# A change to a kernel

A Trainium2 kernel in Tile. Each change is traced through the code before it is run; then its result is given, and at the end why.

## The inputs

From the reference program:

~~~python
D_MODEL = 1024
BATCH = 1
SEQ = 256
DEPTH = 2
PLE_DIM = 256
N_EVEN = (DEPTH + 1) // 2
N_ODD = DEPTH // 2
DA_HEADS = 4
DA_HEAD_DIM = 64
DA_V_DIM = 2 * DA_HEAD_DIM
DA_QK_WIDTH = DA_HEADS * 2 * DA_HEAD_DIM
DA_WIDTH = DA_HEADS * DA_V_DIM
ROPE_THETA = 500000.0
ROT_DIM = DA_HEAD_DIM // 4
Q_BLOCK = 128
SC_WIDTH = 512
SC_WIDTH_CONV = 3
EVEN_IN_WIDTH = 3 * DA_QK_WIDTH // 2 * 2 // 2 * 0 + DA_QK_WIDTH * 2 + DA_WIDTH + 3 * SC_WIDTH
GM_WIDTH = D_MODEL
GM_GROUPS = 8
GM_GROUP_CH = GM_WIDTH // GM_GROUPS
GM_CHUNK = 128
D_FF = 2816
N_EXPERTS = 8
TOP_K = 2
MOE_BLOCK = 256
RMS_EPS = 1e-6
LN_EPS = 1e-5
HEAD_DIM = 64
D_MIX = D_MODEL
N_MIXERS = 4
N_GROUP_HEADS = D_MIX // (N_MIXERS * HEAD_DIM)
QB = 128
NEG = -1e30
TINY = 1e-30
BIG = 1e9
SWA_HEADS = N_GROUP_HEADS
SWA_KV_HEADS = 2
SWA_WINDOW = 128
MLA_HEADS = N_GROUP_HEADS
MLA_Q_RANK = 3 * D_MODEL // 16
MLA_KV_RANK = D_MODEL // 8
MLA_NOPE = 64
MLA_ROPE = 32
MLA_V = 64
ROPE_THETA_2 = 10000.0
NSA_CMP_LEN = 32
def setup_inputs(seed=0):
    out = dict(first_inputs(seed))
    for name, value in second_inputs(seed + 1).items():
        if name != "x":
            out[name + "_2"] = value
    return out
def setup_inputs(seed=0):
    import zlib
    import numpy as np
    out = dict(_drawn_inputs(seed))
    spreads = {}
    factors = {'ln_ple': 3.44,
     'c_ln_b': 4.944,
     'norm_mix_g_2': 8.0,
     'norm_mlp_g_2': 4.542,
     'b_ada_2': 2.674,
     'swa_sinks_2': 28.112,
     'mla_q_norm_g_2': 8.0,
     'mla_kv_norm_g_2': 8.0,
     'nsa_cmp_pos_k_2': 8.0,
     'nsa_cmp_pos_v_2': 31.15,
     'nsa_cmp_k_w1_2': 4.334,
     'nsa_cmp_k_w2_2': 4.198,
     'final_norm_g_2': 8.293}
    for name, (base, spread) in spreads.items():
        noise = np.random.default_rng([zlib.crc32(name.encode()), seed]).standard_normal(out[name].shape)
        drawn = base * np.exp(spread * noise) if base else spread * noise
        out[name] = jnp.asarray(drawn.astype(out[name].dtype))
    for name, factor in factors.items():
        out[name] = (out[name] * factor).astype(out[name].dtype)
    return out
~~~

## The kernel

This version passes the check below. Parts that the changes do not touch are left out, as marked.

~~~python
import contextlib
import math
import concourse.bass as bass
import concourse.tile as tile
from concourse import mybir
F32 = mybir.dt.float32
F32R = mybir.dt.float32r
BF = mybir.dt.bfloat16
I32 = mybir.dt.int32
U32 = mybir.dt.uint32
AF = mybir.ActivationFunctionType
OP = mybir.AluOpType
AX = mybir.AxisListType
# ... lines 14 to 16 left out
KD = 8
# ... lines 18 to 39 left out
class Prog:
    def __init__(self, tc, a, st, look=2, raw=3, dbg=None):
        self.tc, self.nc, self.a, self.st = tc, tc.nc, a, st
# ... lines 43 to 46 left out
        self.adas = iter(())
    def pool(self, name, bufs=1, **k):
        return self.st.enter_context(self.tc.tile_pool(name=name, bufs=bufs, **k))
    def big(self, name, shape, dt=F32):
        return self.p8.tile(shape, dt, tag="B8", name=name)
    def psum(self, tag, name, shape=(128, 512), dt=F32):
        if tag not in self.banks:
            tag = "ac"
        pool = self.pm if tag in ("mm", "st") else self.pp
        return pool.tile(list(shape), dt, tag=tag, name=name, bufs=self.banks[tag])
    def mm(self, name, shape=(128, 512), dt=F32):
        return self.psum("mm", name, shape, dt)
    def ac(self, name, shape=(128, 512), dt=F32):
        return self.psum("ac", name, shape, dt)
# ... lines 61 to 63 left out
    def add(self, gen, name=""):
        if name:
            self.live.add(name)
            def named():
                yield from gen
# ... lines 69 to 93 left out
    def plan(self):
        a = self.a
        ch = []
        def cols(key, w, c0, n=256):
            ch.append((key, [128, KD, n], [(slice(0, n), w[:, c0:c0 + n].rearrange("(k p) n -> p k n", p=128))]))
        def pack(key, w, parts):
            o, segs = 0, []
            for c0, n in parts:
                segs.append((slice(o, o + n), w[:, c0:c0 + n].rearrange("(k p) n -> p k n", p=128)))
                o += n
            ch.append((key, [128, KD, o], segs))
        def rows(key, w, r0, n=256):
            ch.append((key, [128, n // 128, w.shape[1]],
                       [(slice(0, w.shape[1]), w[r0:r0 + n, :].rearrange("(k p) n -> p k n", p=128))]))
# ... lines 108 to 114 left out
        for f in range(12):
# ... lines 116 to 118 left out
            if f > 0:
                rows(("f2", f - 1), a["ffn_w2"][0], 256 * (f - 1))
        rows(("pple", 0), a["ple_proj"][0], 0)
# ... lines 122 to 128 left out
        for n in range(len(steps) + 1):
            if n < len(steps):
                e, f = steps[n]
                for nm, w in (("m1", a["moe_w1"][0, e]), ("m3", a["moe_w3"][0, e])):
                    if f < 5:
                        for h in range(2):
                            ch.append(((nm, e, f, h), [128, 4, 512],
                                       [(slice(0, 512), w[512 * h:512 * h + 512, 512 * f:512 * f + 512]
# ... lines 137 to 139 left out
            if n:
                e, f = steps[n - 1]
                for h in range(2 if f < 5 else 1):
                    rows(("m2", e, f, h), a["moe_w2"][0, e], 512 * f + 256 * h)
        rows(("pple", 1), a["ple_proj"][1], 0)
        for i in range(4):
            cols(("gple", 1, i), a["ple_gate"][1], 256 * i)
        for l in range(2):
# ... lines 148 to 159 left out
            for f in range(17):
                if f < 16:
                    cols(("up", l, f), a["w_up_2"][l], 256 * f)
                if f > 0:
                    rows(("dn", l, f - 1), a["w_down_2"][l], 256 * (f - 1))
# ... lines 165 to 167 left out
    def _load(self):
# ... lines 169 to 171 left out
        for i in range(2):
            t = self.p_raw.tile([128, n, shape[2]], F32, tag="raw", name=f"raw{self.i_load}{i}")
            for sl, src in segs:
                self.nc.sync.dma_start(t[:, :, sl], src[:, n * i:n * i + n])
# ... lines 176 to 178 left out
    def _split(self):
# ... lines 180 to 182 left out
        for raw in self.raws.pop(i):
            hi = self.p_hi.tile(raw.shape, F32R, tag="hi", name=f"hi{i}")
            lo = self.p_lo.tile(raw.shape, F32R, tag="lo", name=f"lo{i}")
            nc.scalar.activation(hi, raw, AF.Copy)
# ... lines 187 to 208 left out
    def hilo(self, hi, lo, src):
        self.nc.scalar.activation(hi, src, AF.Copy)
        self.nc.vector.tensor_sub(lo, src, hi.bitcast(F32))
# ... lines 212 to 224 left out
    def mmT(self, ps, w, x, j, nk=KD, start=True, m=128):
# ... lines 226 to 234 left out
    def mmX(self, ps, x, w, tb, c0=0, nc_=256):
# ... lines 236 to 239 left out
        t = slice(128 * tb, 128 * tb + 128)
        for k in range(KD):
            for p, q in ((xhi, whi), (xhi, wlo), (xlo, whi)):
                nc.tensor.matmul(ps, p[:, k, t], q[:, k, c0:c0 + nc_], start=n == 0, stop=n == 3 * KD - 1,
                                 skip_group_check=True)
                n += 1
    def xt(self, name, n=T):
        return self.p_x.tile([128, KD, n], F32R, tag="X", name=name)
    def begin_x(self, g, sh=None, g2=None):
# ... lines 249 to 254 left out
        if g2 is not None:
            gg = self.p_s.tile([128, KD], F32, tag="gg", name="gg", bufs=1)
# ... lines 257 to 259 left out
    def prep(self, i):
# ... lines 261 to 269 left out
        for n in range(1 if g2 is None else 2):
            sq = (self.p_ph if n else self.p_s).tile([128, 2, T], F32, tag=f"sq{n}", name="sq", bufs=3)
# ... lines 272 to 289 left out
    def get_r(self):
        nc = self.nc
        ssq = self.psum("st", "ssq", (128, 2, 2))
        for n, sq in enumerate(self.sqs):
            for b in range(2):
                nc.tensor.matmul(ssq[:, n, b:b + 1], sq[:, 128 * b:128 * b + 128], self.ones[:, 0:1],
# ... lines 296 to 311 left out
    def spread(self, rc):
        nc = self.nc
        dg = self.p_s.tile([128, 2, 128], F32, tag="diag", name="diag")
        ps = self.psum("st", "rsp", (128, T))
        for b in range(2):
            nc.vector.tensor_scalar(dg[:, b], self.ident, rc[:, b:b + 1], None, op0=OP.mult)
            nc.tensor.matmul(ps[:, 128 * b:128 * b + 128], self.ones, dg[:, b], start=True, stop=True)
        r = self.p_s.tile([128, T], F32, tag="nr", name="nr", bufs=2)
        nc.scalar.activation(r, ps, AF.Copy)
        return r
    def scaled(self, out, ps):
        self.nc.vector.tensor_mul(out, ps, self.r[:, None, :].to_broadcast([128, 2, T]))
    def finish(self, i, ps, gate=None):
        nc = self.nc
        h = self.hT[:, 2 * i:2 * i + 2]
        if gate is None:
            nc.vector.tensor_add(h, h, ps)
        else:
            for j in range(2):
                nc.vector.scalar_tensor_tensor(h[:, j], ps[:, j], gate[:, 2 * i + j:2 * i + j + 1], h[:, j],
                                               op0=OP.mult, op1=OP.add)
        self.prep(i)
    def outproj(self, keys, x, nxt, gate=None):
        for i in range(4):
            w = self.get(keys[i])
            if i == 0:
                self.begin_x(*nxt)
            ps = self.mm("op", (128, 2, T))
            for j in range(2):
                self.mmT(ps[:, j], w, x, 128 * j)
            self.finish(i, ps, gate)
            self.tick(pump=i < 3)
    def ffn(self, nf, up, dkey, nxt, gate=None):
        acc = [self.ac(f"y{i}", (128, 2, T)) for i in range(4)]
        G = {}
        def down(f):
            whi, wlo = self.get(dkey(f))
            ghi, glo = G.pop(f)
            last = f == nf - 1
            if last:
                self.begin_x(*nxt())
            for dt in range(KD):
                ps = acc[dt // 2][:, dt % 2]
                n = 0
                for k in range(2):
                    for p, q in ((whi, ghi), (whi, glo), (wlo, ghi)):
                        self.nc.tensor.matmul(ps, p[:, k, 128 * dt:128 * dt + 128], q[:, k, :],
                                              start=f == 0 and n == 0 and dt % 2 == 0, stop=last and n == 5,
                                              skip_group_check=True)
                        n += 1
                if last and dt % 2:
# ... lines 363 to 369 stand in the diff
                self.tick(pump=f < nf - 1)
        down(nf - 1)
    def gtiles(self):
        ghi = self.p_ph.tile([128, 2, T], F32R, tag="ghi", name="ghi", bufs=2)
        glo = self.p_ph.tile([128, 2, T], F32R, tag="glo", name="glo", bufs=2)
        return ghi, glo
    def setup(self):
        nc, a = self.nc, self.a
        self.p_c = self.pool("const")
        self.p_raw = self.pool("raw", 2 * self.nraw)
        self.p_hi = self.pool("hi", 2 * self.look + 2)
        self.p_lo = self.pool("lo", 2 * self.look + 2)
        self.p_s = self.pool("small", 2)
        self.p_x = self.pool("x", 4)
        self.pm = self.pool("pm", 1, space=PSUM)
    def setup2(self):
        nc, a, c = self.nc, self.a, self.p_c
        xt = self.big("xt", [128, 2, D])
        for q in range(2):
            nc.sync.dma_start(xt[:, :, 512 * q:512 * q + 512],
                              a["x"][0, :, 512 * q:512 * q + 512].rearrange("(b p) d -> p b d", p=128))
        lm = self.p_ph.tile([16, 128], F32, name="lm")
        src = a["ln_mix"]
        nc.scalar.dma_start(lm, bass.AP(tensor=src.tensor, offset=src.offset, ap=[[128, 16], [1, 128]]))
        self.svo = {"ln_mix": 0}
        self.fill()
        jp = self.p_ph.tile([128, 128], F32, name="jp")
        nc.gpsimd.iota(jp, pattern=[[-1, 128]], base=0, channel_multiplier=1, allow_small_or_imprecise_dtypes=True)
        self.ident = c.tile([128, 128], F32, name="ident")
        nc.vector.tensor_scalar(self.ident, jp, 0.0, None, op0=OP.is_equal)
        self.identr = c.tile([128, 128], F32R, name="identr")
        nc.vector.tensor_scalar(self.identr, jp, 0.0, None, op0=OP.is_equal)
        self.ones = c.tile([128, 128], F32, name="ones")
        nc.vector.memset(self.ones, 1.0)
        self.eps_rms = c.tile([128, 1], F32, name="eps_rms")
        nc.vector.memset(self.eps_rms, RMS_EPS)
        self.eps_ln = c.tile([128, 1], F32, name="eps_ln")
        nc.vector.memset(self.eps_ln, LN_EPS)
        self.hT = c.tile([128, KD, T], F32, name="hT")
        ps = self.ac("lmT", (128, 16))
        nc.tensor.transpose(ps, lm, self.ident[:16, :16])
        self.sv = c.tile([128, 224], F32, name="svT_sb")
        nc.vector.tensor_copy(self.sv[:, 0:16], ps)
        self.begin_x(self.col("ln_mix", 0))
        for i in range(4):
            ps = self.ac("xT", (128, 2, T))
            for j in range(2):
                for b in range(2):
                    nc.tensor.transpose(ps[:, j, 128 * b:128 * b + 128],
                                        xt[:, b, 128 * (2 * i + j):128 * (2 * i + j) + 128], self.ident)
            nc.vector.tensor_copy(self.hT[:, 2 * i:2 * i + 2], ps)
            self.prep(i)
        self.pump()
    def vectors(self):
        nc, a = self.nc, self.a
# ... lines 425 to 432 stand in the diff
            nc.sync.dma_start(sv[o:o + n, :], src)
            self.svo[nm] = 16 + o
            o += n
        for nm in ("mla_q_norm_g_2", "mla_kv_norm_g_2"):
            src = a[nm]
            self.svo[nm] = 16 + o
            for l in range(2):
                for d in range(0, src.shape[1], 128):
                    n = min(128, src.shape[1] - d)
                    nc.sync.dma_start(sv[o:o + 1, 0:n], src[l:l + 1, d:d + n])
                    o += 1
        bv = self.p_ph.tile([96, 128], F32, name="bv")
        src = a["b_ada_2"]
        nc.sync.dma_start(bv, bass.AP(tensor=src.tensor, offset=src.offset, ap=[[128, 96], [1, 128]]))
        ps = self.ac("svT", (128, 208))
        nc.tensor.transpose(ps[:, :112], sv, self.ident[:112, :112])
        nc.tensor.transpose(ps[:, 112:208], bv, self.ident[:96, :96])
        nc.vector.tensor_copy(self.sv[:, 16:224], ps)
        self.bada = self.sv[:, 128:224]
    def tables(self):
        nc, c = self.nc, self.p_c
        dn = c.tile([128, 384], F32, name="dn")
        nc.gpsimd.iota(dn[:, :128], pattern=[[-1, 128]], base=0, channel_multiplier=1,
                       allow_small_or_imprecise_dtypes=True)
        nc.gpsimd.iota(dn[:, 128:], pattern=[[-1, 256]], base=128, channel_multiplier=1,
                       allow_small_or_imprecise_dtypes=True)
        self.dn = dn
        self.mb = c.tile([128, 384], F32, name="mb")
        nc.vector.tensor_scalar(self.mb, dn, 0.0, -BIG, op0=OP.is_lt, op1=OP.mult)
        nc.vector.tensor_sub(dn, dn, self.mb)
    def col(self, nm, l=0, n=8):
        o = self.svo[nm] + l * n
        return self.sv[:, o:o + n]
    def late_consts(self):
        nc, c = self.nc, self.p_c
        self.dsw = c.tile([128, 384], F32, name="dsw")
        nc.vector.tensor_scalar(self.dsw, self.dn, 128.0, BIG, op0=OP.is_ge, op1=OP.mult)
        nc.vector.tensor_add(self.dsw, self.dsw, self.dn)
        self.dcm = c.tile([128, 2, 16], F32, name="dcm")
        nc.gpsimd.iota(self.dcm, pattern=[[128, 2], [-16, 16]], base=-31, channel_multiplier=1,
                       allow_small_or_imprecise_dtypes=True)
        t = c.tile([128, 2, 16], F32, name="dcm_t")
        nc.vector.tensor_scalar(t, self.dcm, 0.0, BIG, op0=OP.is_lt, op1=OP.mult)
        self.cval = c.tile([128, 2], F32, name="cval")
        nc.vector.tensor_scalar(self.cval, self.dcm[:, :, 0], 0.0, None, op0=OP.is_ge)
        nc.vector.tensor_add(self.dcm, self.dcm, t)
        self.sinks = c.tile([128, 8], F32, name="sinks")
        s = self.a["swa_sinks_2"]
        nc.scalar.dma_start(self.sinks, bass.AP(tensor=s.tensor, offset=s.offset, ap=[[0, 128], [1, 8]]))
        pi = c.tile([128, 2], F32, name="posb")
        nc.gpsimd.iota(pi, pattern=[[128, 2]], base=0, channel_multiplier=1, allow_small_or_imprecise_dtypes=True)
        self.ropeB = self.rope_tables(pi, FREQ_B, "B")
    def rope_tables(self, pos, freqs, nm):
        nc, c = self.nc, self.p_c
# ... lines 487 to 500 left out
        for cc in (c1, c2, c3):
            nc.vector.scalar_tensor_tensor(ang, k, -cc, ang, op0=OP.mult, op1=OP.add)
# ... lines 503 to 511 left out
        nc.vector.tensor_mul(cos, cos, cos)
        nc.vector.tensor_scalar(cos, cos, -2.0, 1.0, op0=OP.mult, op1=OP.add)
        return cos, sin
    def rope(self, t1, t2, cos, sin, shape, pool, nm):
        nc = self.nc
        u = [pool.tile(list(shape), F32, tag=f"{nm}{i}", name=f"{nm}{i}") for i in range(4)]
        nc.vector.tensor_mul(u[0], t1, cos)
        nc.vector.tensor_mul(u[1], t2, sin)
        nc.vector.tensor_mul(u[2], t2, cos)
        nc.vector.tensor_mul(u[3], t1, sin)
        nc.vector.tensor_sub(t1, u[0], u[1])
        nc.vector.tensor_add(t2, u[2], u[3])
    def ple_proj(self, l):
        nc, a = self.nc, self.a
        pt, hi, lo = self.pt
        w = self.get(("pple", l))
        ps = self.ac("pT", (128, 2, T))
        for k in range(2):
            for b in range(2):
                nc.tensor.transpose(ps[:, k, 128 * b:128 * b + 128], pt[:, b, 128 * k:128 * k + 128], self.ident)
        self.hilo(hi, lo, ps)
        pp = self.big("pp", [128, KD, T])
        for i in range(4):
            ps = self.ac("pps", (128, 2, T))
            for j in range(2):
                self.mmT(ps[:, j], w, (hi, lo), 128 * (2 * i + j), nk=2)
            self.nc.scalar.activation(pp[:, 2 * i:2 * i + 2], ps, AF.Copy)
        return pp
    def ple(self, l, nxt):
        nc = self.nc
        p = self.p_ph
        pt = p.tile([128, 2, T], F32, name="pt")
        nc.scalar.dma_start(pt, self.a["p"][l, 0].rearrange("(b q) e -> q b e", q=128))
        self.pt = (pt, p.tile([128, 2, T], F32R, name="pThi"), p.tile([128, 2, T], F32R, name="pTlo"))
        pp = self.ple_proj(l)
        x = self.nx[0:2]
        for i in range(4):
            w = self.get(("gple", l, i))
            ps = self.mm("pg", (128, 2, T))
            for j in range(2):
                self.mmT(ps[:, j], w, x, 128 * j)
            if i == 0:
                self.begin_x(*nxt)
            sg = self.p_ph.tile([128, 2, T], F32, tag="sg", name="sg", bufs=2)
            self.scaled(sg, ps)
            nc.scalar.activation(sg, sg, AF.Sigmoid)
            nc.vector.tensor_mul(sg, sg, pp[:, 2 * i:2 * i + 2])
            h = self.hT[:, 2 * i:2 * i + 2]
            nc.vector.tensor_add(h, h, sg)
            self.prep(i)
            self.mods()
# ... lines 563 to 599 stand in the diff
    def da_mixer(self):
        nc, a = self.nc, self.a
        p = self.p_ph
        posi = p.tile([128, 2], I32, name="posi")
        nc.scalar.dma_start(posi, a["positions"].rearrange("o (b p) -> p (o b)", p=128))
        posf = p.tile([128, 2], F32, name="posf")
        lpt = p.tile([128, 4, 64], F32, name="lpt")
        s = a["a_lambda"]
        nc.scalar.dma_start(lpt, bass.AP(tensor=s.tensor, offset=s.offset, ap=[[0, 128], [64, 4], [1, 64]]))
        lpp = p.tile([128, 2, 64], F32, name="lpp")
        lsum = p.tile([128, 2], F32, name="lsum")
        cw = p.tile([128, 4, 3], F32, name="cw")
        nc.scalar.dma_start(cw, a["a_conv_w"][0].rearrange("(c p) w -> p c w", p=128))
        zc = p.tile([128, 4, T + 2], F32, name="zc")
        nc.gpsimd.memset(zc[:, :, 0:2], 0.0)
        qp = self.big("qp", [128, 4, 2, T])
        nc.gpsimd.memset(qp[64:128, :, 0], 0.0)
        nc.gpsimd.memset(qp[0:64, :, 1], 0.0)
        kT = p.tile([128, 4, T], F32, name="kT")
        v = p.tile([128, 2, 512], F32, name="v")
        x = self.nx[0:2]
        qk = self.big("qk", [128, 2, 1024])
        xhi, xlo = self.xt("ahi"), self.xt("alo")
        oA = {}
        for i in range(6):
            w = self.get(("ain", i))
            ps = self.mm("qkv", (128, 2, 256))
            for tb in range(2):
                self.mmX(ps[:, tb], x, w, tb)
            for tb in range(2):
                o = qk[:, tb, 256 * i:256 * i + 256] if i < 4 else v[:, tb, 256 * (i - 4):256 * (i - 3)]
                nc.scalar.activation(o, ps[:, tb], AF.Identity, scale=self.rc[:, tb:tb + 1])
            if i == 0:
                self.da_tables(posi, posf, lpt, lpp, lsum)
            if i == 1:
                self.vectors()
            if i == 3:
                cos, sin = self.ropeA
                qv = qk.rearrange("p b (h d) -> p b h d", d=64)
                cb = cos[:, :, None, :].to_broadcast([128, 2, 16, 8])
                sb = sin[:, :, None, :].to_broadcast([128, 2, 16, 8])
                self.rope(qv[:, :, :, 0:8], qv[:, :, :, 8:16], cb, sb, (128, 2, 16, 8), p, "ra")
            self.tick()
        def trans(h):
            ps = self.ac("qkT", (128, 512))
            for c0 in (0, 512):
                for b in range(2):
                    nc.tensor.transpose(ps[:, c0 // 2 + 128 * b:c0 // 2 + 128 * b + 128],
                                        qk[:, b, c0 + 128 * h:c0 + 128 * h + 128], self.ident)
            nc.scalar.activation(qp[0:64, h, 0], ps[0:64, 0:256], AF.Copy)
            nc.scalar.activation(qp[64:128, h, 1], ps[64:128, 0:256], AF.Copy)
# ... lines 651 to 654 left out
        nc.vector.tensor_scalar(self.subg, self.col("a_subln", 0, 1), 1.0 - (0.8 - 0.6 * math.exp(0.0)), None,
# ... lines 656 to 662 left out
        for n, i in enumerate((8, 10, 9, 11, 6, 7)):
# ... lines 664 to 668 left out
            if i in (8, 9):
                csb = p.tile([128, 2, T], F32, tag="csb", name="csb")
                nc.vector.tensor_mul(csb, ps, self.r2[:, None, :].to_broadcast([128, 2, T]))
# ... lines 672 to 686 left out
    def da_norm(self, i, oA, xhi, xlo):
        nc, p = self.nc, self.p_ph
        while len([h for h in oA if h // 2 == i]) < 2:
            yield
# ... lines 691 to 698 left out
        yield
        ps = self.ac("onT", (128, 2, T))
        for h in (0, 1):
            o = oA[2 * i + h]
            for b in range(2):
                nc.vector.tensor_scalar(o[:, b], o[:, b], r[:, 2 * h + b:2 * h + b + 1], None, op0=OP.mult)
                nc.tensor.transpose(ps[:, h, 128 * b:128 * b + 128], o[:, b], self.ident)
        sl = slice(2 * i, 2 * i + 2)
# ... lines 707 to 709 left out
    def da_tables(self, posi, posf, lpt, lpp, lsum):
        nc, p = self.nc, self.p_ph
# ... lines 712 to 714 left out
        nc.vector.tensor_reduce(lsum, lpp, axis=AX.X, op=OP.add)
# ... lines 716 to 726 left out
    def softmax(self, s, nm, e, sm, sink=None):
        nc = self.nc
        nc.vector.tensor_reduce(nm[:, 0:1], s[:, 0:128], axis=AX.X, op=OP.max, negate=sink is None)
        nc.vector.tensor_reduce(nm[:, 1:2], s[:, 128:384], axis=AX.X, op=OP.max, negate=sink is None)
# ... lines 731 to 734 left out
    def ptrans(self, e, nm):
        nc = self.nc
        ps = self.psum("pT", "pTp", (128, 384))
        for i, (c, o) in enumerate(((0, 0), (128, 128), (256, 256))):
            nc.tensor.transpose(ps[:, o:o + 128], e[:, c:c + 128], self.ident)
# ... lines 740 to 744 left out
    def da_head(self, h, qp, kT, v, oA):
        nc, p = self.nc, self.p_ph
        S = []
        for c in range(2):
            ps = self.psum("S", "S", (128, 384))
            self.scores(ps, qp[:, h, c], kT[:, h])
            S.append(ps)
        yield
        E = []
        sm = p.tile([128, 2, 2], F32, tag="sm", name="sm", bufs=4)
        nm = p.tile([128, 2, 2], F32, tag="nm", name="nm", bufs=4)
# ... lines 756 to 760 left out
        yield
        nc.vector.reciprocal(sm, sm)
        nc.vector.tensor_scalar(sm[:, 1], sm[:, 1], self.nlam, None, op0=OP.mult)
        for b, sl in ((0, slice(0, 128)), (1, slice(128, 384))):
# ... lines 765 to 767 left out
        yield
        ps = self.ptrans(E[0], "w")
        pt = p.tile([128, 384], F32, tag="pt", name="pt", bufs=2)
        nc.scalar.activation(pt, ps, AF.Copy)
        yield
        o = self.psum("oT", "oT", (128, 2, 128))
        hs = slice(128 * h, 128 * h + 128)
# ... lines 775 to 778 left out
        nc.scalar.activation(oA[h], o, AF.Copy)
    def gm_consts(self):
        nc, a = self.nc, self.a
        p = self.p_ph
# ... lines 783 to 786 left out
        nc.vector.tensor_mul(ws, ws, tri[:, None, :].to_broadcast([128, 8, 128]))
        self.wsT = p.tile([128, 8, 128], F32, name="wsT")
        for i in range(2):
            ps = self.ac("wsT", (128, 4, 128))
            for j in range(4):
                nc.tensor.transpose(ps[:, j], ws[:, 4 * i + j], self.ident)
# ... lines 793 to 801 left out
    def gm_mixer(self):
        nc = self.nc
        p = self.p_ph
        x = self.nx[0:2]
        v = self.big("gv", [128, 2, 1024])
        u = self.big("gu", [128, KD, T])
        xhi, xlo = self.xt("ghi8"), self.xt("glo8")
        sums = p.tile([128, 2, 4], F32, name="lns")
        for i in range(4):
# ... lines 811 to 819 left out
            self.mods()
            self.tick()
        def ln():
            mu = p.tile([128, 2], F32, name="lnmu")
            nc.vector.tensor_reduce(mu, sums, axis=AX.X, op=OP.add)
# ... lines 825 to 831 left out
            yield
            for tb in range(2):
# ... lines 834 to 836 left out
                yield
# ... lines 838 to 847 left out
        for i in range(4):
# ... lines 849 to 855 left out
            nc.vector.tensor_add(t, ps, self.cbs.rearrange("p (g s) -> p g s", s=128)[:, 2 * i:2 * i + 2, None, :]
                                 .to_broadcast([128, 2, 2, 128]))
# ... lines 858 to 861 left out
    def moe(self, nxt):
        nc, a = self.nc, self.a
        p = self.p_ph
        rw = p.tile([128, KD, NE], F32, name="rw")
        nc.scalar.dma_start(rw, a["router_w"][0].rearrange("(k p) e -> p k e", p=128))
        rwh = p.tile([128, KD, NE], F32R, name="rwh")
        rwl = p.tile([128, KD, NE], F32R, name="rwl")
# ... lines 869 to 879 left out
        nc.scalar.activation(lgs, lg, AF.Copy)
        lp = self.ac("lg", (128, 2, NE))
        for b in range(2):
            nc.tensor.transpose(lp[:, b], lgs[:, 128 * b:128 * b + 128], self.ident[:NE, :NE])
# ... lines 884 to 887 left out
        for s in range(2):
            for b in range(2):
                for q in range(2):
# ... lines 891 to 895 left out
                    if q:
                        nc.scalar.activation(o, ps.bitcast(F32), AF.Copy)
# ... lines 898 to 924 left out
        nc.vector.tensor_reduce(cnt, rk[:, 2], axis=AX.X, op=OP.max)
# ... lines 926 to 939 left out
        self.hilo(ghl[:, :, :, 2], ghl[:, :, :, 3], self.rc[:, :, None].to_broadcast([128, 2, NE]))
# ... lines 941 to 951 left out
        def slotsT(S, ST, gs):
# ... lines 953 to 963 left out
            nc.vector.tensor_reduce(gs, pg, axis=AX.X, op=OP.add)
# ... lines 965 to 968 left out
        def gather(pair):
            if pair % 2:
                g = [self.big("xgh", [128, KD, 2, 128], F32R), self.big("xgl", [128, KD, 2, 128], F32R)]
            else:
                g = [self.xt(n).rearrange("p k (e t) -> p k e t", e=2) for n in ("xgh", "xgl")]
            for s in range(2):
                for i in range(4):
# ... lines 976 to 982 left out
                    if i % 2:
                        nc.scalar.activation(o, ps, AF.Copy)
                    else:
                        nc.vector.tensor_copy(o, ps)
                    yield
# ... lines 988 to 992 left out
        def up(e, f, prev):
# ... lines 994 to 1013 left out
            nc.scalar.activation(t[:, :n], H[0][:, :n], AF.Silu, scale=gs[:, e, 1:2])
# ... lines 1015 to 1017 left out
        def gtrans(e, f):
            nf = 4 if f < 5 else 2
            t = G.pop((e, f))
            ps = self.psum("gT", "gTp", (128, 4, 128))
            for j in range(nf):
                nc.tensor.transpose(ps[:, j], t[:, 128 * j:128 * j + 128], self.ident)
            hi = p.tile([128, 4, 128], F32R, tag="gth", name="gth", bufs=2)
            lo = p.tile([128, 4, 128], F32R, tag="gtl", name="gtl", bufs=2)
            self.hilo(hi[:, :nf], lo[:, :nf], ps[:, :nf])
            GT[e, f] = hi, lo
        def down(e, f):
            nf = 4 if f < 5 else 2
            hi, lo = GT.pop((e, f))
            if f == 0:
                Y[e] = [self.psum("Y", "Y0", (128, 512)), self.psum("Y", "Y1", (128, 512))]
            for h in range(nf // 2):
# ... lines 1034 to 1042 left out
        def combine(e):
# ... lines 1044 to 1046 left out
            for q in range(2):
                sl = slice(512 * q, 512 * q + 512)
# ... lines 1049 to 1051 left out
            yield
            for i in range(4):
# ... lines 1054 to 1064 left out
                yield
# ... lines 1066 to 1079 left out
    def moe_rest(self, xtk, S0, ST0, gs0, cni, rks, slots, slotsT):
        nc, a, tc = self.nc, self.a, self.tc
        p = self.p_ph
        n = nc.values_load(cni[0:1, 0:1], min_val=0, max_val=T)
        with tc.If(n > 128):
# ... lines 1085 to 1089 left out
            xg = p.tile([128, KD, 128], F32, tag="yl", name="xg2", bufs=1)
            W = [self.big("w20", [128, 2048]), self.big("w21", [128, 2048])]
            P = [self.ac("P20"), self.ac("P21")]
            Y = [self.psum("Y", "Y20"), self.psum("Y", "Y21")]
# ... lines 1094 to 1099 left out
            for e in range(NE):
# ... lines 1101 to 1110 left out
                for f in range(11):
                    for ps, nm in zip(H, ("moe_w1", "moe_w3")):
                        w = W[nw % 2].rearrange("p (k n) -> p k n", k=KD)
# ... lines 1114 to 1116 left out
                        for k in range(KD):
                            nc.tensor.matmul(ps, xg[:, k], w[:, k], start=k == 0, stop=k == KD - 1)
                    nc.scalar.activation(t, H[0], AF.Silu, scale=gs[:, e, 1:2])
                    nc.vector.scalar_tensor_tensor(t, H[1], gs[:, e, 1:2], t, op0=OP.mult, op1=OP.mult)
                    for j in range(2):
                        nc.tensor.transpose(gT[:, j], t[:, 128 * j:128 * j + 128], self.ident)
# ... lines 1123 to 1142 left out
    def small_weights(self, l):
        nc, a = self.nc, self.a
        p = self.p_ph
        s = {}
        def ld(nm, shape, src):
            t = p.tile(shape, F32, name=f"{nm}")
            nc.scalar.dma_start(t, src)
# ... lines 1150 to 1157 left out
    def group(self, ps, w, x, c0, m, bias, half=None):
        nc = self.nc
        self.mmT(ps[:m, :T + 2], w, x, c0, m=m)
        t = self.p_ph.tile([128, T], F32, tag="zt", name="zt", bufs=3)
# ... lines 1162 to 1164 left out
    def mix2(self, l):
        nc = self.nc
        p = self.p_ph
# ... lines 1168 to 1172 left out
        def col():
            self.nb += 1
            return bias[:, self.nb - 1:self.nb]
        def groups(key, *ms):
# ... lines 1177 to 1179 left out
            for m in ms:
                ps = self.mm("zp", (128, T + 2))
                b = col()
# ... lines 1183 to 1188 left out
        def put(out, tb, rows=slice(0, 128), scale=1.0, cols=slice(0, T), b=None):
            t, b0 = tb
            nc.scalar.activation(out, t[rows, cols], AF.Identity, bias=(b0 if b is None else b)[rows], scale=scale)
        def transposed(z, m, out, row0=0):
            ps = self.ac("zT", (128, 2, 128))
            for b in range(2):
                nc.tensor.transpose(ps[:, b, :m], z[row0:row0 + m, 128 * b:128 * b + 128],
                                    self.ident[row0:row0 + m, row0:row0 + m])
            nc.vector.tensor_copy(out, ps[:, :, :m])
        def values(nm, tb, m=128):
# ... lines 1199 to 1201 left out
            yield o
            transposed(z, m, o)
        zq0, zkv = groups("c0", 128, 128)
# ... lines 1205 to 1208 left out
        z1, zsv = groups("c1", 108, 128)
        m1 = p.tile([128, T], F32, name="cq1")
        put(m1[:108], z1, slice(0, 108))
        gl = p.tile([128, 2, 12], F32, name="gl")
        kpe = p.tile([128, 2, 32], F32, name="kpe")
        ps = self.ac("z1T", (128, 2, 44))
        for b in range(2):
            nc.tensor.transpose(ps[:, b], m1[64:108, 128 * b:128 * b + 128], self.ident[64:108, 64:108])
# ... lines 1217 to 1224 left out
        def padded(key, nm, place):
            t = p.tile([128, 4, T], F32, tag="qz", name=nm, bufs=2)
            for h in range(4):
                z = slice(0, 64) if place[h] else slice(64, 128)
                nc.gpsimd.memset(t[z, h], 0.0)
            r = groups(key, 128, 128)
            for i, tb in enumerate(r):
                b = col()
                nc.vector.tensor_scalar(b, tb[1], 0.125, None, op0=OP.mult)
                for h in (2 * i, 2 * i + 1):
                    d = slice(64 * place[h], 64 * place[h] + 64)
                    q = slice(64 * (h % 2), 64 * (h % 2) + 64)
# ... lines 1237 to 1243 left out
        zk, zc = groups("c3", 128, 128)
        k = p.tile([128, T], F32, name="swk")
        put(k, zk)
        cc = {}
        for i, nm in enumerate("kv"):
            t = p.tile([128, T], F32, name="c" + nm + "2")
            d = slice(64 * i, 64 * i + 64)
            nc.vector.tensor_scalar(t[0:64], zc[0][d], zc[1][d], None, op0=OP.add)
            nc.vector.tensor_scalar(t[64:128, 0:T - 1], zc[0][d, 1:T], zc[1][d], None, op0=OP.add)
            cc[nm] = t
# ... lines 1254 to 1258 left out
        self.add(self.compress(l, cc, p))
        nq = padded("c4", "nsq", (0, 0, 0, 0))
        zk, zv = groups("c5", 128, 128)
# ... lines 1262 to 1280 left out
        for i, tb in enumerate(groups("c7", 128, 128)):
            put(mk[:, i], tb)
        vv = [values(f"mbv{i}", tb) for i, tb in enumerate(groups("c8", 128, 128))]
# ... lines 1284 to 1290 left out
        if self.r1 is not None:
            r, g = self.r1
            for k in range(KD):
# ... lines 1294 to 1297 left out
    def head(self, po, kt, h, q, k, v, dist, slope, ahi, alo, sink=None, gate=None, part=(True, True), scale=None):
        nc, p = self.nc, self.p_ph
        ps = self.psum("S", "S", (128, 384))
        self.scores(ps, q, k)
        yield
# ... lines 1303 to 1307 left out
        nm = p.tile([128, 2], F32, tag="nm", name="nm", bufs=4)
# ... lines 1309 to 1315 left out
        yield
# ... lines 1317 to 1319 left out
        for b, sl in ((0, slice(0, 128)), (1, slice(128, 384))):
            nc.vector.tensor_scalar(s[:, sl], s[:, sl], sm[:, b:b + 1], None, op0=OP.mult)
        yield
        pp = self.ptrans(s, "w")
        pt = p.tile([128, 384], F32, tag="pt", name="pt", bufs=2)
        nc.scalar.activation(pt, pp, AF.Copy)
        yield
        self.pv_out(po, kt, h, ahi, alo, part, lambda out, a, b: self.pv(out, v[:, 0], v[:, 1], pt, a, b))
    def pv_out(self, po, kt, h, ahi, alo, part, f):
        nc = self.nc
        kk = kt + h // 2
        if h % 2 == 0 and part[0]:
            po[kk] = self.psum("oT", "oT", (128, T))
# ... lines 1333 to 1336 left out
    def cmp_head(self, po, h, q, slope, ahi, alo, gate):
        nc, p = self.nc, self.p_ph
        ps = self.psum("S", "Sc", (128, 2, 16))
        for b in range(2):
            nc.tensor.matmul(ps[:, b, :15], q[:, 128 * b:128 * b + 128], self.kcmp[:, :15], start=True, stop=True)
        yield
# ... lines 1343 to 1345 left out
        nm = p.tile([128, 2], F32, tag="nm", name="nm", bufs=4)
        sm = p.tile([128, 2], F32, tag="sm", name="sm", bufs=4)
        nc.vector.tensor_reduce(nm, sv, axis=AX.X, op=OP.max, negate=True)
        for b in range(2):
            nc.scalar.activation(sv[:, b], sv[:, b], AF.Exp, bias=nm[:, b:b + 1], accum_out=sm[:, b:b + 1])
        yield
# ... lines 1352 to 1356 left out
        yield
        pp = self.psum("pT", "cTp", (16, T))
        for b in range(2):
            nc.tensor.transpose(pp[:15, 128 * b:128 * b + 128], sv[:, b], self.ident)
        pt = p.tile([16, T], F32, tag="cpt", name="cpt", bufs=1)
        nc.scalar.activation(pt[:15], pp[:15], AF.Copy)
        yield
# ... lines 1364 to 1366 left out
    def compress(self, l, cc, p):
# ... lines 1368 to 1371 left out
        for x in "kv":
# ... lines 1373 to 1375 left out
            nc.tensor.transpose(pp, sw["pos" + x], self.ident[:16, :16])
# ... lines 1377 to 1379 left out
            c = cc[x]
            for j in range(2):
                src = c[:, 16 * j:16 * j + 240].rearrange("p (n j i) -> p j n i", j=8, i=2)[:, :, :, 0]
                nc.vector.tensor_tensor(blk[:, 8 * j:8 * j + 8, :15], src,
                                        pos[:, 8 * j:8 * j + 8, None].to_broadcast([128, 8, 15]), op=OP.add)
            yield
# ... lines 1386 to 1390 left out
            nc.scalar.activation(hT[:, :15], ps[:, :15], AF.Copy)
# ... lines 1392 to 1400 left out
            yield
# ... lines 1402 to 1408 left out
            yield
    def mla_pre(self, l, m0, m1, mk_, kpe, ahi, alo):
        nc, sw, p = self.nc, self.sw, self.p_ph
# ... lines 1412 to 1414 left out
        gq = self.col("mla_q_norm_g_2", l, 2)
        nc.vector.tensor_scalar(m0, m0, gq[:, 0:1], None, op0=OP.mult)
        nc.vector.tensor_scalar(m1[:64], m1[:64], gq[:64, 1:2], None, op0=OP.mult)
        nc.vector.tensor_scalar(mk_, mk_, self.col("mla_kv_norm_g_2", l, 1), None, op0=OP.mult)
        yield
        ps = self.ac("mss", (128, 2, 2))
        for b in range(2):
            s = slice(128 * b, 128 * b + 128)
            nc.tensor.matmul(ps[:, 0, b:b + 1], sq[0][:, s], self.ones[:, 0:1], start=True, stop=False)
            nc.tensor.matmul(ps[:, 0, b:b + 1], sq[1][:64, s], self.ones[:64, 0:1], start=False, stop=True)
            nc.tensor.matmul(ps[:, 1, b:b + 1], sq[2][:, s], self.ones[:, 0:1], start=True, stop=True)
# ... lines 1426 to 1430 left out
        yield
# ... lines 1432 to 1434 left out
        for b in range(2):
            s = slice(128 * b, 128 * b + 128)
# ... lines 1437 to 1441 left out
            yield
# ... lines 1443 to 1445 left out
            yield
        cos, sin = self.ropeB
        cb4 = cos[:, :, None, :].to_broadcast([128, 2, 4, 16])
        sb4 = sin[:, :, None, :].to_broadcast([128, 2, 4, 16])
        self.rope(qm[:, :, :, 64:80], qm[:, :, :, 80:96], cb4, sb4, (128, 2, 4, 16), p, "rb")
        self.rope(kpe[:, :, 0:16], kpe[:, :, 16:32], cos, sin, (128, 2, 16), p, "rc")
        nc.vector.tensor_copy(km[:, :, :, 64:96], kpe[:, :, None, :].to_broadcast([128, 2, 4, 32]))
        yield
        qk = self.big("mqk", [96, 4, 512])
        for h in range(4):
            ps = self.ac("mqT", (128, 512))
            for b in range(2):
                nc.tensor.transpose(ps[:96, 128 * b:128 * b + 128], qm[:, b, h], self.ident)
                nc.tensor.transpose(ps[:96, 256 + 128 * b:256 + 128 * b + 128], km[:, b, h], self.ident)
            nc.scalar.activation(qk[:, h], ps[:96], AF.Copy)
            if h % 2:
                yield
# ... lines 1463 to 1466 left out
    def mod_in(self, l, half):
        mod = self.mod[l]
        o = 24 * half
        g = self.p_c.tile([128, 8], F32, name=f"G{l}{half}")
        nm = "norm_mlp_g_2" if half else "norm_mix_g_2"
        self.nc.vector.scalar_tensor_tensor(g, mod[:, o + 8:o + 16], 1.0, self.col(nm, l), op0=OP.add, op1=OP.mult)
        return g, mod[:, o:o + 8]
    def mlp2(self, l):
        nc = self.nc
        p = self.p_ph
# ... lines 1477 to 1486 left out
                nc.vector.tensor_mul(t[:, j], P[j][:, :T], self.r)
                nc.vector.tensor_scalar(t[:, j], t[:, j], P[j][:, T:T + 1], 0.0, op0=OP.add, op1=OP.max)
            nc.scalar.activation(t, t, AF.Square)
            g = self.gtiles()
            self.hilo(g[0], g[1], t)
            return g
        self.ffn(16, up, lambda f: ("dn", l, f),
                 lambda: self.mod_in(1, 0) if l == 0 else (self.col("final_norm_g_2"),), self.mod[l][:, 40:48])
    def ffn1(self):
        nc = self.nc
        x = self.nx[0:2]
        def up(f):
            H = []
            for nm in ("f1", "f3"):
                w = self.get((nm, f))
                ps = self.mm("H", (128, 2, T))
                for j in range(2):
                    self.mmT(ps[:, j], w, x, 128 * j)
                H.append(ps)
                self.tick()
            t = self.p_ph.tile([128, 2, T], F32, tag="gu", name="gu", bufs=2)
            u = self.p_ph.tile([128, 2, T], F32, tag="gv", name="gv", bufs=2)
            self.scaled(t, H[0])
            nc.scalar.activation(t, t, AF.Silu)
            self.scaled(u, H[1])
            nc.vector.tensor_mul(t, t, u)
            g = self.gtiles()
            self.hilo(g[0], g[1], t)
            return g
        self.ffn(11, up, lambda f: ("f2", f), lambda: (self.col("ln_ple", 0),))
    @contextlib.contextmanager
    def phase(self, name, nbig, **banks):
        tp = self.tc.tile_pool
        with tp(name="ph_" + name, bufs=1, reuse_waits="tile") as p, \
                tp(name="big_" + name, bufs=nbig, reuse_waits="tile") as p8, \
                tp(name="ps_" + name, bufs=1, space=PSUM, reuse_waits="tile") as pp:
            self.p_ph, self.p8, self.pp = p, p8, pp
            self.banks = dict(mm=3, st=1, ac=4)
            self.banks.update(banks)
            yield
    def build(self):
        nc = self.nc
        self.plan()
        self.setup()
        self.r1 = None
        with self.phase("pre", 1):
            self.setup2()
        with self.phase("da", 2):
            x = self.da_mixer()
            self.outproj([("aout", i) for i in range(4)], x, (self.col("ln_ffn", 0),))
        self.dump("h1", self.hT)
# ... lines 1538 to 1544 stand in the diff
                self.ple(0, (self.col("ln_mix", 1),))
                self.mods(32)
            self.dump("h3", self.hT)
        with self.phase("gm", 2):
            x = self.gm_mixer()
            self.outproj([("cout", i) for i in range(4)], x, (self.col("ln_ffn", 1),))
        self.dump("h4", self.hT)
        with self.phase("moe", 4, Y=2, ac=2):
            self.moe((self.col("ln_ple", 1),))
        self.dump("h5", self.hT)
        with self.phase("ple1", 1):
            self.late_consts()
            self.ple(1, self.mod_in(0, 0) + (self.col("final_norm"),))
        for l in range(2):
            with self.phase(f"m{l}", 2, S=1, oT=1, ac=2):
                x = self.mix2(l)
                self.outproj([("wout", l, i) for i in range(4)], x, self.mod_in(l, 1), self.mod[l][:, 16:24])
# ... lines 1562 to 1568 stand in the diff
        r = self.r
        g = self.col("final_norm_g_2")
        for k in range(KD):
            nc.vector.scalar_tensor_tensor(self.hT[:, k], self.hT[:, k], g[:, k:k + 1], r, op0=OP.mult, op1=OP.mult)
        with self.phase("fin", 1):
            o = self.big("out", [128, 2, D])
            for b in range(2):
                for q in range(2):
                    ps = self.ac("oTp", (128, 512))
                    for j in range(4):
                        nc.tensor.transpose(ps[:, 128 * j:128 * j + 128],
                                            self.hT[:, 4 * q + j, 128 * b:128 * b + 128], self.ident)
                    if q:
                        nc.scalar.activation(o[:, b, 512:1024], ps, AF.Copy)
                    else:
                        nc.vector.tensor_copy(o[:, b, 0:512], ps)
                nc.sync.dma_start(self.a["out"][0, 128 * b:128 * b + 128, :], o[:, b])
_INS = ['x', 'p', 'positions', 'ln_mix', 'ln_ffn', 'ln_ple', 'a_w_in', 'a_lambda', 'a_subln', 'a_conv_w', 'a_w_out',
        'ffn_w1', 'ffn_w3', 'ffn_w2', 'c_w_in', 'c_ln_g', 'c_ln_b', 'c_w_s', 'c_b_s', 'c_w_out', 'router_w', 'moe_w1',
        'moe_w3', 'moe_w2', 'ple_gate', 'ple_proj', 'final_norm', 'c_2', 'norm_mix_g_2', 'norm_mlp_g_2', 'w_ada_2',
        'b_ada_2', 'w_in_2', 'w_out_2', 'swa_sinks_2', 'mla_q_norm_g_2', 'mla_kv_norm_g_2', 'mla_w_uq_2',
        'mla_w_ukv_2', 'nsa_cmp_pos_k_2', 'nsa_cmp_pos_v_2', 'nsa_cmp_k_w1_2', 'nsa_cmp_k_w2_2', 'nsa_cmp_v_w1_2',
        'nsa_cmp_v_w2_2', 'w_up_2', 'w_down_2', 'final_norm_g_2']
def build(tc, args, dbg=None):
    with contextlib.ExitStack() as st:
        Prog(tc, args, st, dbg=dbg).build()
def kernel(**inputs):
    import numpy as _np
    import concourse.bacc as _bacc
    from concourse.bass_utils import run_bass_kernel_spmd as _run
    nc = _bacc.Bacc("TRN2", target_bir_lowering=False, num_devices=1)
    arrays, args = {}, {}
    for name in _INS:
        x = _np.ascontiguousarray(inputs[name])
        arrays[f"in_{name}_dram"] = x
        args[name] = nc.dram_tensor(f"in_{name}_dram", x.shape, mybir.dt.from_np(x.dtype), kind="ExternalInput").ap()
    args["out"] = nc.dram_tensor("out_0_dram", (1, T, D), F32, kind="ExternalOutput").ap()
    with tile.TileContext(nc) as tc:
        build(tc, args)
    r = _run(nc, [arrays], core_ids=[0])
    return r.results[0]["out_0_dram"]
~~~

## The check

Each version is built for the chip and then run in the instruction-level simulator with its race detector on. The run must end, and the outputs must be finite and agree with the reference within bounds. A version can fail by a data race, a semaphore race, a deadlock, NaN or inf, wrong values, a read of memory that it has not written, or a refusal by the build. The simulator fills memory that was never written with NaN and refuses most reads of bytes that still belong to an earlier tile. Tile gives a tile its slot at its first write; tiles of one tag take their slots in the order in which the code first writes them, while other ready work may be reordered; a deadlock over slots is found when the kernel is built.

## Change 1, to the kernel above

~~~diff
--- before.py
+++ after.py
@@ -363,7 +363,7 @@
                     self.finish(dt // 2, acc[dt // 2], gate)
         for f in range(nf):
             G[f] = up(f)
-            self.mods(2 if nf == 11 or f % 2 else 1)
+            self.mods(3 if nf == 11 and f % 4 else 2)
             self.tick()
             if f:
                 down(f - 1)
@@ -425,8 +425,7 @@
         sv = self.p_ph.tile([112, 128], F32, name="sv")
         nc.gpsimd.memset(sv, 0.0)
         o = 0
-        for nm in ("a_subln", "ln_ffn", "ln_ple", "final_norm", "norm_mix_g_2", "norm_mlp_g_2", "final_norm_g_2",
-                   "c_2"):
+        for nm in ("a_subln", "ln_ffn", "ln_ple", "final_norm", "norm_mix_g_2", "norm_mlp_g_2", "final_norm_g_2"):
             src = a[nm]
             n = math.prod(src.shape) // 128
             src = bass.AP(tensor=src.tensor, offset=src.offset, ap=[[128, n], [1, 128]])
@@ -563,37 +562,39 @@
             self.tick(pump=i < 3)
     def ada_init(self):
         nc = self.nc
-        self.cact = self.p_c.tile([128, 8], F32, name="cact")
-        nc.scalar.activation(self.cact, self.col("c_2"), AF.Silu)
+        p = self.p_ph
         self.mod = [self.p_c.tile([128, 48], F32, name=f"mod{l}") for l in range(2)]
-    def ada(self, pool, *groups):
-        nc = self.nc
-        for l, g in groups:
-            acc = pool.tile([128, 2048], F32, tag="adacc", name="adacc", bufs=1)
-            for k in range(KD):
-                w = pool.tile([128, 2048], F32, tag="adaw", name="adaw")
-                nc.sync.dma_start(w, self.a["w_ada_2"][l, 128 * k:128 * k + 128, 2048 * g:2048 * g + 2048])
-                for h in range(2):
-                    s = slice(1024 * h, 1024 * h + 1024)
-                    if k:
-                        nc.vector.scalar_tensor_tensor(acc[:, s], w[:, s], self.cact[:, k:k + 1], acc[:, s],
-                                                       op0=OP.mult, op1=OP.add)
-                    else:
-                        nc.vector.tensor_scalar(acc[:, s], w[:, s], self.cact[:, 0:1], None, op0=OP.mult)
-                if k < KD - 1:
-                    yield
-            row = pool.tile([1, 2048], F32, tag="adarow", name="adarow", bufs=1)
-            for j in range(4):
-                ps = self.psum("st", "adaps", (1, 512))
-                nc.tensor.matmul(ps, self.ones[:, 0:1], acc[:, 512 * j:512 * j + 512], start=True, stop=True)
-                nc.scalar.activation(row[:, 512 * j:512 * j + 512], ps, AF.Copy)
-            rows = pool.tile([16, 128], F32, tag="adarows", name="adarows", bufs=1)
-            nc.sync.dma_start(rows, row)
-            ps = self.psum("st", "adaT", (128, 16))
-            nc.tensor.transpose(ps, rows, self.ident[:16, :16])
-            o = 16 * g
-            nc.vector.tensor_add(self.mod[l][:, o:o + 16], ps, self.bada[:, 48 * l + o:48 * l + o + 16])
-            yield
+        cc = p.tile([64, 16], F32, name="cc")
+        nc.scalar.dma_start(cc, self.a["c_2"][0].rearrange("(k g) -> k g", g=16))
+        nc.scalar.activation(cc, cc, AF.Silu)
+        cb = p.tile([64, 16, 8], F32, name="ccb")
+        nc.vector.tensor_copy(cb, cc[:, :, None].to_broadcast([64, 16, 8]))
+        ps = self.psum("st", "cT", (128, 64))
+        nc.tensor.transpose(ps, cb.rearrange("k g c -> k (g c)"), self.ident[:64, :64])
+        self.cact = self.p_c.tile([128, 64], F32, name="cact")
+        nc.vector.tensor_copy(self.cact, ps)
+        self.csel = self.p_c.tile([128, 8], F32, name="csel")
+        nc.vector.tensor_reduce(self.csel, self.ident.rearrange("p (g c) -> p c g", c=8), axis=AX.X, op=OP.add)
+    def ada(self, pool, l):
+        nc = self.nc
+        acc = pool.tile([128, 768], F32, tag="adacc", name="adacc", bufs=1)
+        src = self.a["w_ada_2"][l].rearrange("(k g) (c n) -> (g c) k n", g=16, c=8)
+        for k0 in range(0, 64, 2):
+            if k0:
+                yield
+            w = pool.tile([128, 2, 768], F32, tag="adaw", name="adaw")
+            nc.sync.dma_start(w, src[:, k0:k0 + 2])
+            for j in range(2):
+                k = k0 + j
+                if k:
+                    nc.vector.scalar_tensor_tensor(acc, w[:, j], self.cact[:, k:k + 1], acc, op0=OP.mult, op1=OP.add)
+                else:
+                    nc.vector.tensor_scalar(acc, w[:, j], self.cact[:, 0:1], None, op0=OP.mult)
+        ps = self.psum("st", "adaps", (128, 6, 8))
+        for j in range(6):
+            nc.tensor.matmul(ps[:, j], acc[:, 128 * j:128 * j + 128], self.csel, start=True, stop=True)
+        nc.vector.tensor_add(self.mod[l].rearrange("p (c j) -> p j c", j=6), ps,
+                             self.bada[:, 48 * l:48 * l + 48].rearrange("p (c j) -> p j c", j=6))
     def mods(self, n=1):
         for _ in range(n):
             next(self.adas, None)
@@ -1538,7 +1539,7 @@
         with self.tc.tile_pool(name="ada0", bufs=2, reuse_waits="tile") as pool:
             with self.phase("ffn", 1):
                 self.ada_init()
-                self.adas = self.ada(pool, (0, 0), (0, 1), (0, 2))
+                self.adas = self.ada(pool, 0)
                 self.ffn1()
             self.dump("h2", self.hT)
             with self.phase("ple0", 1):
@@ -1562,7 +1563,7 @@
             self.dump(f"m{l}", self.hT)
             with self.phase(f"f{l}", 1), self.tc.tile_pool(name=f"ada1{l}", bufs=2, reuse_waits="tile") as pool:
                 if l == 0:
-                    self.adas = self.ada(pool, (1, 0), (1, 1), (1, 2))
+                    self.adas = self.ada(pool, 1)
                 self.mlp2(l)
                 self.mods(16)
             self.dump(f"f{l}", self.hT)
~~~

### Trace

1. The hunks in order.
   - `ffn`: the number of `mods` calls per trip changes.
   - `vectors`: `"c_2"` leaves the list, so later rows of `sv` and their `svo` offsets move by 8.
   - `ada_init`: phase tiles `cc` [64,16] and `ccb` [64,16,8], a `st` PSUM tile `cT` (128,64), const tiles `cact` [128,64] and `csel` [128,8].
   - `ada`: one generator per layer, `adacc` [128,768], `adaw` [128,2,768] with two slots, a `st` tile `adaps` (128,6,8), and one add into `mod[l]`.
   - `build`: the two calls pass a layer number instead of groups.

2. Does the generator finish before `mod` is read? For k0=0 there is no yield. For k0=2, 4, ..., 62 the yield comes before the load. Call 1 runs k0=0 and stops before k0=2. Call 17 runs k0=32. Call 32 runs k0=62, leaves the loop and runs the six matmuls and the add. So 32 calls are needed, and the 32nd ends with exhaustion, which `next(self.adas, None)` absorbs.

3. Layer 0: `3 if nf == 11 and f % 4 else 2` parses as `3 if (nf == 11 and f % 4) else 2`. Trips f=0, 4, 8 give 2 each and the eight others give 3, in total 6+24=30. `ple(0, ...)` calls `self.mods()` four times, so calls 31 and 32 fall at i=0 and i=1. `self.mods(32)` is then empty. The first printed reader is `self.mod_in(0, 0)`, evaluated in phase `ple1`. The pool `ada0` encloses both phases `ffn` and `ple0`, so its tiles are live through call 32.

4. Layer 1: nf=16 makes the condition false, giving 2 per trip. After f=0 there are 2, after f=7 there are 16, after f=15 there are 32. The reader `self.mod_in(1, 0)` is called through `nxt()` inside `down(nf - 1)`, which stands after the loop. Is call 32 really before it? In trip f=15 `self.mods(...)` precedes `down(14)`, and `down(15)` follows the loop. The write to `mod[1]` is traced first, with no call to spare. The trailing `mods(16)` would have been too late, so the exact count matters; 16*2=32 meets it.

5. Rows of `sv` with a subln of one row: 1+16+16+8+16+16+8=81. The q norms add 2 per layer for width 192 (4 rows) and the kv norms add 2, ending at 87 where it was 95. All fit 112. `svo` is set from the running `o`, so `mla_q_norm_g_2` moves consistently. `bada` is `self.sv[:, 128:224]`, fed from `ps[:, 112:208]` copied to column 16 onwards: 16+112=128, unchanged. The only printed use of `col("c_2")` is in the removed line; omitted lines are not judged.

6. Is the input vector laid out as the accumulation needs? `cc[k, g] = c[16k+g]`, 64*16=1024 elements, passed through Silu in place. `ccb[k, g, c]` repeats it eight times, so the view `k (g c)` is [64,128]. Its transpose with `self.ident[:64, :64]` is [128,64], the shape of `cT`. Thus `cact[8g+c, k] = silu(c[16k+g])`. The DMA writes all of `cc`, the copy writes all of `ccb`, and the copy out of PSUM writes all 64 columns. The transpose reads SBUF and VectorE evacuates PSUM, both legal.

7. The weight source has row 16k+g and column 768c+n. Can `(g c)` be one partition step? The g step is 6144 and the c step 768; 8*768=6144, so the merged dim is step 768, count 128. The k step is 16*6144=98304, n is contiguous. Last partition 127 is g=15, c=7: 127*768=97536, plus 767 gives 98303, the end of the 16-row block. With k=63 the end is 63*98304+98303=6291455, the last element of 1024*6144. In bounds. The destination keeps its partitions in dim 0, as the Trainium skill's DMA rules require, with 3 KiB runs.

8. Accumulation: k=0 writes all 768 columns by `tensor_scalar`, so the k=1 read of `acc` is initialised. In a middle trip k0=32, columns 32 and 33 of `cact` pair with `w[:, 0]` and `w[:, 1]`; in the last, 62 and 63. `adaw` has two slots, and each `w` is fully read within its own trip before another is requested, so slot reuse waits only on earlier vector reads. No cycle forms. The in-place `acc` reads and writes use identical addresses, and both SBUF inputs start at partition 0.

9. The fold: `ident` viewed as p c g and reduced over g gives `csel[p, c]=1` exactly when p mod 8 is c. The reduction is innermost, output [128,8] fp32. Matmul j contracts over p: `ps[m, j, c] = sum_g acc[8g+c, 128j+m]`. That is column 768c+128j+m = 128(6c+j)+m of the product. The destination view `p (c j) -> p j c` with j=6 addresses column 6c+j. The bias view uses the same order inside `48 * l`. For c=7, j=5 the column is 47. A swapped order would be a wrong value; these agree, and all 48 columns get written.

10. Could the six `start=True` matmuls in one bank spoil each other? The output is 48 fp32 words, 192 bytes. By the Trainium skill's PSUM page, `first_mm` clears bits over the bank and keeps data; each region here receives a single matmul that overwrites. Nothing accumulates later, so the earlier columns survive. The vector add takes one PSUM input and one SBUF input, within the one-PSUM-input rule.

11. The `st` tag has one slot. `cT` is written and copied out before any other printed `st` request in `ada_init`. `adaps` is written and read without a yield between. Could it land between `ssq` and its read? `mods` runs in the caller, not in the middle of the printed statements of `get_r` or `spread`; part of `get_r` is left out. The four old `adaps` tiles and `adaT` per group are replaced by a single one, with its reader directly behind it.

12. Space: the ada pool was 8192+2*8192+8192+512=33280 bytes per partition and is now 3072+2*6144=15360. The `ffn` phase gains 64+512 bytes. The const pool gains 224 for `cact` and 32 for `csel`, 256 bytes, which also stand in later phases. The total of those phases cannot be formed from the printed lines; growth is small.

13. The removed row tiles: `row` to `rows` by DMA disappears with both its consumers, so no read is left of `adarow` or `adarows`. `ones`, `ident` and `bada` are written in `setup2` and `vectors`, both before phase `ffn`.

14. Weighing: no fault follows from the printed lines. The riskiest access is the read of `mod[1]` by `mod_in(1, 0)`, closed by the 32nd call in `self.mods(3 if nf == 11 and f % 4 else 2)` at f=15. Next is the column order of `mod`, closed by `"p (c j) -> p j c"` on both destination and bias. A residual risk is the 256 bytes of constants in an unseen total, or an unseen use of `c_2`. The forecast is a pass.

Verdict before the run: it passes the check (chance of passing: 91 in 100).

### Result

The version passed the check.

## Why change 1 passed

A near version read memory that it had not written, or went out of bounds:

~~~text
RuntimeError: Attempt to read data for sbuf tensor mod1_1650 (id: 222) accessed memory that's uninitialized
~~~

From that version to this one:

~~~diff
--- before.py
+++ after.py
@@ -426,6 +426,5 @@
         nc.gpsimd.memset(sv, 0.0)
         o = 0
-        for nm in ("a_subln", "ln_ffn", "ln_ple", "final_norm", "norm_mix_g_2", "norm_mlp_g_2", "final_norm_g_2",
-                   "c_2"):
+        for nm in ("a_subln", "ln_ffn", "ln_ple", "final_norm", "norm_mix_g_2", "norm_mlp_g_2", "final_norm_g_2"):
             src = a[nm]
             n = math.prod(src.shape) // 128
@@ -582,4 +581,6 @@
         src = self.a["w_ada_2"][l].rearrange("(k g) (c n) -> (g c) k n", g=16, c=8)
         for k0 in range(0, 64, 2):
+            if k0:
+                yield
             w = pool.tile([128, 2, 768], F32, tag="adaw", name="adaw")
             nc.sync.dma_start(w, src[:, k0:k0 + 2])
@@ -590,5 +591,4 @@
                 else:
                     nc.vector.tensor_scalar(acc, w[:, j], self.cact[:, 0:1], None, op0=OP.mult)
-            yield
         ps = self.psum("st", "adaps", (128, 6, 8))
         for j in range(6):
@@ -596,5 +596,4 @@
         nc.vector.tensor_add(self.mod[l].rearrange("p (c j) -> p j c", j=6), ps,
                              self.bada[:, 48 * l:48 * l + 48].rearrange("p (c j) -> p j c", j=6))
-        yield
     def mods(self, n=1):
         for _ in range(n):
~~~

`ffn` hands out a fixed number of generator steps. For layer 1, `self.mods(3 if nf == 11 and f % 4 else 2)` gives 2 in each of 16 trips, so 32 calls. `down(nf - 1)` then evaluates `nxt()`, which is `self.mod_in(1, 0)` and reads `mod[1]`.

The printed `ada` has 32 load trips. The `if k0:` above `yield` skips the pause before the first load, so there are 31 pauses. Call 32 does k0=62, leaves the loop and runs the six matmuls and the `tensor_add` into `mod[1]`. The write is traced before the read, with no call to spare.

The near version paused after every trip, k0=62 included: 32 pauses. Its matmuls and add needed call 33, which for layer 1 came only from `self.mods(16)` after `mlp2`. `mod_in(1, 0)` therefore read `mod1_1650` unwritten, and the message names that tensor. Layer 0 had 30 calls in `ffn1` and four more in `ple(0, ...)`, so its call 33 fell at i=2 there, before `mod_in(0, 0)`. The rule is generator counting in the code, together with the stated refusal of unwritten reads. Tile orders conflicting accesses as traced and does not bring a later write forward past an earlier-traced read of the same bytes. Moving the pause is what cures it; the `yield` removed after the add comes too late in the generator to matter.

The trace in hindsight. The forecast was right. Steps 2 and 4 decided it: 32 calls needed, 16*2=32 supplied before `down(15)`, and `mods(16)` too late. The near version's message confirms that one call fewer in reserve fails. Recounted: 6+24=30 calls in `ffn1`, 87 `sv` rows, last source element 6291455, old pool 33280 and new 15360 bytes. The pass settles the space that step 12 could not total, the unseen uses of `c_2` in step 5 and the hidden part of `get_r` in step 11, for the build and simulator only; a chip was not run.

To carry over. When work is spread over a generator stepped a fixed number of times, count the calls up to the first reader and the pauses before the final write, since a pause after the last trip costs one more call.
